# A change to a kernel

A Trainium2 kernel in raw Bass. Each change is traced through the code before it is run; then its result is given, and at the end why.

## The inputs

From the reference program:

~~~python
D_MODEL = 1024
BATCH = 1
SEQ = 256
DEPTH = 2
N_MIXERS = 2
N_A = (DEPTH + 1) // 2
N_B = DEPTH // 2
LRU_WIDTH = D_MODEL
N_LRU_BLOCKS = 4
LRU_BLOCK = LRU_WIDTH // N_LRU_BLOCKS
CONV_WIDTH = 4
LRU_C = 8.0
A_MIN = 0.9
A_MAX = 0.999
HEAD_DIM = 64
N_HEADS = D_MODEL // HEAD_DIM
Q_BLOCK = 128
D_FF = int(math.ceil(8 * D_MODEL / 3 / 256)) * 256
RMS_EPS = 1e-6
DEPTH_2 = 1
MOBA_HEADS = 8
MOBA_HEAD_DIM = 64
MOBA_WIDTH = MOBA_HEADS * MOBA_HEAD_DIM
MOBA_BLOCK = 256
MOBA_TOPK = 3
MOBA_QCHUNK = 128
HGRN_HEADS = 4
HGRN_KDIM = 128
HGRN_VDIM = 128
HGRN_WIDTH = HGRN_HEADS * HGRN_VDIM
HGRN_CHUNK = 64
LOG_DECAY_MASK = -1e4
EXP_CLIP = 30.0
REL_BUCKETS = 32
REL_MAX_DIST = 2048
PLE_DIM = 256
NEG_INF = -1e30
IN_COLS = (MOBA_WIDTH,) * 4 + (HGRN_HEADS * HGRN_KDIM,) * 2 + (HGRN_WIDTH,) * 2 + (D_MODEL,) * 2
IN_WIDTH = sum(IN_COLS)
_drawn_inputs = setup_inputs
def setup_inputs(seed=0):
    out = dict(first_inputs(seed))
    for name, value in second_inputs(seed + 1).items():
        if name != "x":
            out[name + "_2"] = value
    return out
def setup_inputs(seed=0):
    import zlib
    import numpy as np
    out = dict(_drawn_inputs(seed))
    spreads = {}
    factors = {'lru_gate_b': 8.0,
     'q_norm_gain_2': 8.0,
     'k_norm_gain_2': 8.0,
     'hgrn_out_gain_2': 4.085,
     'rel_bias_2': 5.824}
    for name, (base, spread) in spreads.items():
        noise = np.random.default_rng([zlib.crc32(name.encode()), seed]).standard_normal(out[name].shape)
        drawn = base * np.exp(spread * noise) if base else spread * noise
        out[name] = jnp.asarray(drawn.astype(out[name].dtype))
    for name, factor in factors.items():
        out[name] = (out[name] * factor).astype(out[name].dtype)
    return out
~~~

## The kernel

This version passes the check below. Parts that the changes do not touch are left out, as marked.

~~~python
import math
from contextlib import ExitStack
import concourse.bass as bass
from concourse import mybir
F32 = mybir.dt.float32
F32R = mybir.dt.float32r
U32 = mybir.dt.uint32
ALU = mybir.AluOpType
ACT = mybir.ActivationFunctionType
P = 128
S = 256
D = 1024
DT = D // P
FF = 2816
PAIR = 2 * S
CHUNK = 2048
HALF = CHUNK // 2
RAWS = 4
RING = 3
AHEAD = 2
WIDE = 512
# ... lines 22 to 45 left out
ROWS_A = (("mix_norm", 16), ("ffn_norm", 16), ("final_norm", 8), ("b_in", 16), ("conv_w", 32),
# ... lines 47 to 54 left out
N_A = sum(n for _, n in ROWS_A)
N_B = sum(n for _, n in ROWS_B)
# ... lines 57 to 71 left out
def unit_bank(b0, q, a):
    return 4 + a if q == 2 else (b0 + 2 * q + a) % 4
X_BANKS = (6, 7, 4, 5)
# ... lines 75 to 82 stand in the diff
def parts_done(c, n):
    return n if c == 0 else 2 * c + 2 + n
def landed(c):
# ... lines 86 to 97 left out
def build(nc, t, out):
    ctx = ExitStack()
    with ctx:
        def sb(name, shape, dt=F32):
            return ctx.enter_context(nc.sbuf_tensor(name, shape, dt))
        def sem(name):
            return ctx.enter_context(nc.semaphore(name))
        raw = sb("raw", [P, RAWS, CHUNK])
        whi = sb("whi", [P, RING, CHUNK], F32R)
        wlo = sb("wlo", [P, RING, CHUNK], F32R)
        const = sb("const", [P, CONST["suffix"]])
        h = sb("h", [P, 2, D])
        xboth = sb("xboth", [P, 2, DT, S], F32R)
# ... lines 111 to 116 left out
        par = sb("par", [P, N_A + N_B])
# ... lines 118 to 126 left out
        rc = over("rc", 17, [P, 4, PAIR])
# ... lines 128 to 136 left out
        ple_hi = over("ple_hi", 8, [P, 4, WIDE], F32R)
        ple_lo = over("ple_lo", 18, [P, 4, WIDE], F32R)
        p_tok = over("p_tok", 26, [P, 2, S])
        phi = over("phi", 28, [P, 2, S], F32R)
        plo = over("plo", 30, [P, 2, S], F32R)
        ple = [ple_first, over("ple_second", 76, [P, 2, WIDE])]
# ... lines 143 to 202 left out
        mhi = over("mhi", 12, [P, DT, S], F32R)
        mlo = over("mlo", 34, [P, DT, S], F32R)
        bank = [ctx.enter_context(nc.psum_tensor(f"bank{n}", [P, PAIR], F32)) for n in range(8)]
# ... lines 206 to 217 left out
        edge = diag[:, 0, 0:24].rearrange("p (t f) -> p t f", f=DT)
# ... lines 219 to 221 left out
        s_x = [sem(f"x_in{n}") for n in range(2)]
        s_ident, s_gain, s_par, s_const, s_p, s_relb = map(
            sem, ("ident_in", "gain_in", "par_in", "const_in", "p_in", "relb_in"))
        raw_full = [[sem(f"raw_full{n}_{half}") for half in range(2)] for n in range(RAWS)]
        hi_done, lo_dve = map(sem, ("hi_done", "lo_dve"))
        chunk_done = sem("chunk_done")
        banks_read = sem("banks_read")
        gain_t, gain_done, par_t, par_done, bkt_done, bkt_out, bias_in, p_t, p_hi, p_lo = map(
            sem, ("gain_t", "gain_done", "par_t", "par_done", "bkt_done", "bkt_out", "bias_in", "p_t", "p_hi",
                  "p_lo"))
        xt_mm, x_hi, x_lo, sq_ready, ms_ready, sd_ready, rt_ready, tok_ready, mean_ready, rs_ready, h2_ready = map(
            sem, ("xt_mm", "x_hi", "x_lo", "sq_ready", "ms_ready", "sd_ready", "rt_ready", "tok_ready",
                  "mean_ready", "rs_ready", "h2_ready"))
        s_ple = [sem(f"ple_in{n}") for n in range(2)]
        ple_hi_done, ple_lo_done, ple_mm, ple_read, ple_act = map(
            sem, ("ple_hi_done", "ple_lo_done", "ple_mm", "ple_read", "ple_act"))
        bout_in, fgain_in, hg_ready = map(sem, ("bout_in", "fgain_in", "hg_ready"))
        sp_abs, tap_ready, rc_hi, rc_lo, sq_dve = map(
            sem, ("sp_abs", "tap_ready", "rc_hi", "rc_lo", "sq_dve"))
        first_t, first_hi, first_lo = map(sem, ("first_t", "first_hi", "first_lo"))
        w_first = [sem(f"w_first{n}") for n in range(4)]
        bias_rows = sem("bias_rows")
        bias_added = sem("bias_added")
        warm_ready = sem("warm_ready")
        sd_first, rt_first, x_scaled = map(sem, ("sd_first", "rt_first", "x_scaled"))
        s_turned, x_turned = map(sem, ("turned_masks_in", "x_turned"))
        lru_const, gate_mm, gate_read, a_ready, mult_ready, y_ready, y_hi, y_lo = map(
            sem, ("lru_const", "gate_mm", "gate_read", "a_ready", "mult_ready", "y_ready", "y_hi", "y_lo"))
        xt_blocks, xt_pool, xt_act = map(sem, ("xt_blocks", "xt_pool", "xt_act"))
        sig_ready, gt_blocks, gt_turned, gt_moved, g_hi, g_lo, acc_mm, acc_read = map(
            sem, ("sig_ready", "gt_blocks", "gt_turned", "gt_moved", "g_hi", "g_lo", "acc_mm", "acc_read"))
        z_mm, z_read, past_ready, w_ready, w_turned, w_pool, w_act, pv_mm, o_hi, o_lo = map(
            sem, ("z_mm", "z_read", "past_ready", "w_ready", "w_turned", "w_pool", "w_act", "pv_mm", "o_hi", "o_lo"))
        msq, msq_hi, msq_lo, mss, msd, mn_ready, mean_in = map(
            sem, ("msq", "msq_hi", "msq_lo", "mss", "msd", "mn_ready", "mean_in"))
        sc_mm, nm_ready, p_exp, p_ready, p_turned, p_pool, p_act, mpv_mm, mpv_read = map(
            sem, ("sc_mm", "nm_ready", "p_exp", "p_ready", "p_turned", "p_pool", "p_act",
                  "mpv_mm", "mpv_read"))
        gate_sig, ya_ready, ya_hi, ya_lo = map(sem, ("gate_sig", "ya_ready", "ya_hi", "ya_lo"))
        f_in, f_ready, k_sig, lv_sub, lv_exp, lv_ready, lv_mm, lv_read, lv_zero = map(
            sem, ("f_in", "f_ready", "k_sig", "lv_sub", "lv_exp", "lv_ready", "lv_mm", "lv_read", "lv_zero"))
        yo_mm, yo_sq, yo_sq_lo, yo_mean, yo_sd, yo_read, yb_ready, yb_hi, yb_lo = map(
            sem, ("yo_mm", "yo_sq", "yo_sq_lo", "yo_mean", "yo_sd", "yo_read", "yb_ready", "yb_hi", "yb_lo"))
        mt_mm, m_ready, m_hi, m_lo, pg_mm, pg_sig, fin_ready, y_out = map(
            sem, ("mt_mm", "m_ready", "m_hi", "m_lo", "pg_mm", "pg_sig", "fin_ready", "y_out"))
        dve_own, act_own = sem("dve_own"), sem("act_own")
# ... lines 268 to 284 left out
        def _(sp):
            def tiles(c, n):
                return raw[:, c % RAWS, :].rearrange("p (k n) -> p k n", n=n)
            def load(c, dst, src):
                half = dst.shape[1] // 2
                for part in range(2):
                    if c >= RAWS:
                        sp.wait_ge(lo_dve, parts_done(c - RAWS, (part + 1) * parts(c - RAWS) // 2))
                    rows = slice(part * half, (part + 1) * half)
                    sp.dma_start(dst[:, rows], src[:, rows]).then_inc(raw_full[c % RAWS][part], 16)
# ... lines 295 to 298 left out
            def gates(name, n):
                c = STAGES[name][0]
                for g in range(2):
                    sp.wait_ge(lo_dve, parts_done(c - RAWS, (g + 1) * parts(c - RAWS) // 2))
                    sp.dma_start(raw[:, c % RAWS, g * HALF:(g + 1) * HALF].rearrange("p (k n) -> p k n", n=S),
                                 w_gate[n][:, g]).then_inc(raw_full[c % RAWS][g], 16)
            def ffn(layer):
                c0 = STAGES[f"ffn_in{layer}"][0]
                for c in range(2 * FFN_PAIRS):
                    for part in range(2):
                        sp.wait_ge(lo_dve, parts_done(c0 + c - RAWS, part + 1))
                        rows = slice(2 * part, 2 * part + 2)
# ... lines 311 to 327 left out
                for c in range(FFN_PAIRS):
                    for part in range(2):
                        n, k = divmod(4 * c + 2 * part, 2 * FFN_PAIRS)
                        sp.wait_ge(lo_dve, parts_done(c0 + c - RAWS, part + 1))
# ... lines 332 to 338 left out
            for n in range(4):
                sp.dma_start(tiles(0, S)[:, 2 * n:2 * n + 2, :], w_in[4][:, 2 * n:2 * n + 2, :]).then_inc(w_first[n], 16)
            rows = (
# ... lines 342 to 381 left out
            for j in range(3):
                cols = slice(j // 2 * WIDE, (j // 2 + 1) * WIDE)
                sp.wait_ge(fin_ready, j + 1)
                sp.dma_start(out_v[:, j % 2, cols], h[:, j % 2, cols]).then_inc(y_out, 16)
            for half in range(2):
                cols = slice(WIDE + half * S, WIDE + (half + 1) * S)
# ... lines 388 to 390 left out
        @block.tensor
        def _(pe):
            def chunk_ready(i, c):
                part_ready(c, parts(c))
            def part_ready(c, n):
                pe.wait_ge(hi_done, parts_done(c, n))
                pe.wait_ge(lo_dve, parts_done(c, n))
            def product(dst, slot, w0, hi, lo, start, stop, shared=False):
                wh, wl = whi[:, slot, w0:w0 + P], wlo[:, slot, w0:w0 + P]
                nc.tensor.matmul(dst, wh, hi, start=start, stop=False, skip_group_check=shared)
                nc.tensor.matmul(dst, wh, lo, start=False, stop=False, skip_group_check=shared)
                return nc.tensor.matmul(dst, wl, hi, start=False, stop=stop, skip_group_check=shared)
            def product_tok(dst, slot, w0, hi, lo, start, stop):
                wh, wl = whi[:, slot, w0:w0 + S], wlo[:, slot, w0:w0 + S]
                nc.tensor.matmul(dst, hi, wh, start=start, stop=False)
                nc.tensor.matmul(dst, lo, wh, start=False, stop=False)
                return nc.tensor.matmul(dst, hi, wl, start=False, stop=stop)
            def columns_part(c, b, hi, lo, k0, k1, ready, count, k_tiles=DT, cols=S):
# ... lines 409 to 411 left out
                for k in range(k0, k1):
                    if k % (k_tiles // parts(c)) == 0:
                        part_ready(c, k // (k_tiles // parts(c)) + 1)
                    if k % 2 == 0:
# ... lines 416 to 422 stand in the diff
                    last.then_inc(chunk_done, 1)
            def columns_planes(c, b):
                for m in range(2):
                    dst = bank[(b + m) % 4]
                    pe.wait_ge(banks_read, b + m + 1)
                    for k in range(DT):
                        if m == 0 and k % (DT // 2) == 0:
                            part_ready(c, k // (DT // 2) + 1)
                        w0 = k * S + m * P
                        nc.tensor.matmul(dst[:, :].rearrange("p (x n) -> p x n", x=2), whi[:, c % RING, w0:w0 + P],
                                         xboth[:, :, k, :], start=k == 0, stop=False, skip_group_check=True)
                        last = nc.tensor.matmul(dst[:, 0:S], wlo[:, c % RING, w0:w0 + P], xhi[:, k, :],
                                                start=False, stop=k == DT - 1, skip_group_check=True)
                last.then_inc(chunk_done, 1)
            def columns_first(c, b, hi, lo, ready, count, k_tiles=DT, cols=S):
                columns_part(c, b, hi, lo, 0, k_tiles, ready, count, k_tiles, cols)
            def columns(i, c, b, hi, lo, k_tiles=DT, cols=S, tok=False, between=None, after=2):
                part_ready(c, 1)
                for q in range(cols // S):
                    pe.wait_ge(banks_read, at(i, 4, b + q + 1))
                    dst = bank[(b + q) % 4]
                    for m in range(2):
                        for k in range(k_tiles):
# ... lines 446 to 451 left out
                            if tok:
                                last = product_tok(d, c % RING, k * cols, hi[:, k, m * P:(m + 1) * P],
                                                   lo[:, k, m * P:(m + 1) * P], **ends)
                            else:
                                last = product(d, c % RING, k * cols + q * S + m * P, hi[:, k, :],
                                               lo[:, k, :], **ends)
                last.then_inc(chunk_done, 1)
            def product_wide(dst, slot, k, hi, lo, start, stop):
                wh, wl = (w[:, slot, k * WIDE:(k + 1) * WIDE] for w in (whi, wlo))
                nc.tensor.matmul(dst, hi, wh, start=start, stop=False)
                nc.tensor.matmul(dst, hi, wl, start=False, stop=False)
# ... lines 463 to 496 left out
            def outputs_wide(name, hi, lo, ready, xn, between={}):
                c0, _, b0 = STAGES[name]
                def part(c, k0, k1):
# ... lines 500 to 505 left out
                    for k in range(k0, k1):
# ... lines 507 to 511 left out
                        for a in range(2):
                            last = product_wide(bank[(b0 + 2 * n + a) % 4][:, :], (c0 + c) % RING, k,
                                                hi[:, kk, a * P:(a + 1) * P], lo[:, kk, a * P:(a + 1) * P],
                                                kk == 0, kk == DT - 1)
# ... lines 516 to 532 left out
                pe.wait_ge(ready, count)
                transposes(xn, 2)
                transposes(xn, 3)
# ... lines 536 to 543 stand in the diff
                            pe.wait_ge(x_scaled, 2 * a + f0 // WIDE + 1)
                        last = nc.tensor.transpose(bank[FIRST_BANKS[j][m]][:, m * S + a * P:m * S + (a + 1) * P],
                                                   scaled[:, a, f0:f0 + P], ident)
                        if a and j == 0 and m == 0:
                            last.then_inc(first_t, 1)
                    if a:
                        last.then_inc(chunk_done, 1)
            def p_transposes():
                pe.wait_ge(s_p, 16)
                for m in range(2):
                    for a in range(2):
# ... lines 555 to 570 stand in the diff
            p_transposes()
# ... lines 572 to 585 stand in the diff
                nc.tensor.transpose(bank[5][:, N_A:N_A + N_B], prow[0:N_B, 1, :], ident[0:N_B, 0:N_B])\
                    .then_inc(par_t, 1)
            def gates(name, n0):
                c = STAGES[name][0]
                chunk_ready(None, c)
                for q in range(4):
# ... lines 592 to 596 left out
                    for m in range(2):
                        for k in range(2):
                            last = product(bank[4 + q][:, m * S:(m + 1) * S], c % RING,
                                           (2 * q + k) * S + m * P, rchi[:, 2 * n + k, :],
# ... lines 601 to 607 stand in the diff
            columns_part(c0, b0, xhi, xlo, 2, 4, x_lo, 0)
            parameters()
            columns_part(c0, b0, xhi, xlo, 4, DT, x_lo, 0)
# ... lines 611 to 614 left out
            pe.wait_ge(ple_act, 3)
# ... lines 616 to 623 left out
            def ffn(layer):
                c0, _, b0 = STAGES[f"ffn_in{layer}"]
                xn = 1 + 2 * layer
                for p, (q, r) in enumerate(IN_ORDER):
# ... lines 628 to 631 left out
                    for k in range(4):
# ... lines 633 to 637 left out
                        for a in range(2):
                            last = product_wide(bank[unit_bank(b0, q, a)][:, :], (c0 + p) % RING, k,
                                                xhi[:, kk, a * P:(a + 1) * P], xlo[:, kk, a * P:(a + 1) * P],
                                                kk == 0, kk == DT - 1)
# ... lines 642 to 755 left out
            def level(j):
# ... lines 757 to 765 left out
                for n in range(HGRN_HEADS):
# ... lines 767 to 775 left out
                    else:
                        late = q[:, n * S:(n + 1) * S].rearrange("p (b t) -> p b t", t=2 * m)[:, :, m:]
# ... lines 778 to 868 left out
            def gate_part(c, a, k0, k1):
                n, r = OUT_ORDER[c]
                for k in range(k0, k1):
# ... lines 872 to 874 left out
                    last = product_wide(bank[(b0 + 2 * n + a) % 4][:, :], (c0 + c) % RING, k,
                                        xhi[:, kk, a * P:(a + 1) * P], xlo[:, kk, a * P:(a + 1) * P],
                                        kk == 0, kk == DT - 1)
                return last
            def gate_half(c, half):
                dst = bank[6 + half][:, 0:S]
                for k in range(4):
                    kk = 4 * OUT_ORDER[c][1] + k
                    xh, xl = xhi[:, kk, P:], xlo[:, kk, P:]
                    wh, wl = (w[:, (c0 + c) % RING, k * WIDE + half * S:k * WIDE + (half + 1) * S] for w in (whi, wlo))
                    nc.tensor.matmul(dst, xh, wh, start=kk == 0, stop=False)
                    nc.tensor.matmul(dst, xh, wl, start=False, stop=False)
                    last = nc.tensor.matmul(dst, xl, wh, start=False, stop=kk == DT - 1)
                return last
            for c in range(4):
# ... lines 890 to 902 left out
                        last.then_inc(pg_mm, 1)
                last.then_inc(chunk_done, 1)
                if c == 0:
# ... lines 906 to 911 stand in the diff
                nc.gpsimd.tensor_copy(bucket_bias[:, first:end], relb[:, b:b + 1].broadcast_to([8, end - first]))
            nc.gpsimd.tensor_copy(bucket_bias[:, S - 16:S], relb[:, 0:16][:, ::-1]).then_inc(bkt_done, 1)
            pool.wait_ge(hi_done, parts_done(6, 2))
            for c in (7, 8, 9):
                pool.wait_ge(chunk_done, c - RING + 5)
                for n in range(2):
                    part = slice(n * HALF, (n + 1) * HALF)
                    pool.wait_ge(raw_full[c % RAWS][n], landed(c))
                    nc.gpsimd.tensor_copy(whi[:, c % RING, part], raw[:, c % RAWS, part]).then_inc(hi_done, 1)
            def x_moves(xn, half):
                pool.wait_ge(xt_blocks, XT_BLOCKS[xn, half])
                for i in range(2):
                    rows = slice(32 * i, 32 * i + 32)
                    for f in range(4):
                        dst = x_part[xn % 2][32 * f:32 * f + 32].rearrange("p k (a n) -> p k a n", n=P)
                        last = nc.gpsimd.tensor_copy(dst[:, :, :, rows], x_blocks[xn % 2][rows, :, f])
# ... lines 928 to 949 left out
            for layer in range(2):
                x_moves(1 + 2 * layer, 1)
                for q in range(FFN_PAIRS):
# ... lines 953 to 955 left out
                    for i in range(2):
                        rows = slice(32 * i, 32 * i + 32)
# ... lines 958 to 982 left out
        def _(act):
# ... lines 984 to 988 left out
            def split_part(c, n):
                width = CHUNK // parts(c)
                part = slice(n * width, (n + 1) * width)
                if c == 0:
                    act.wait_ge(w_first[n], 16)
                else:
                    act.wait_ge(raw_full[c % RAWS][n], landed(c))
                nc.scalar.activation(whi[:, c % RING, part], raw[:, c % RAWS, part], ACT.Copy).then_inc(hi_done, 1)
            def split(c):
                if c >= RING:
                    act.wait_ge(chunk_done, c - RING + 5)
# ... lines 1000 to 1011 left out
            def x_moves(xn, half):
                act.wait_ge(xt_blocks, XT_BLOCKS[xn, half])
                for i in range(2, 4):
                    rows = slice(32 * i, 32 * i + 32)
# ... lines 1016 to 1019 left out
            def norm_hi(xn, j):
# ... lines 1021 to 1032 left out
                else:
                    src = [bank[FIRST_BANKS[j][m] if xn == 0 else X_BANKS[j]] for m in range(2)]
# ... lines 1035 to 1061 left out
            act.dma_start(const[:, 0:P], t["consts"][:, 0:P]).then_inc(s_ident, 16)
            act.dma_start(prow[0:16, 0, :], t["mix_norm"].rearrange("l (t p) -> (l t) p", p=P))\
                .then_inc(s_gain, 16)
# ... lines 1065 to 1075 stand in the diff
                .then_inc(sd_first, 1)
            act.wait_ge(s_x[1], 16)
            act.wait_ge(sq_ready, 1)
            nc.scalar.activation(sq[:, :], h[:, 1, :], ACT.Square, accum_out=stat[:, 1:2]).then_inc(sq_ready, 1)
            act.wait_ge(sq_ready, 2)
            act.sem_inc(sq_ready, 1)
            act.sem_inc(sq_ready, 1)
            nc.scalar.activation(stat[:, 7:8], stat[:, 1:2], ACT.Sqrt, scale=1.0 / D, bias=eps).then_inc(sd_ready, 1)
            split_part(0, 0)
# ... lines 1085 to 1098 stand in the diff
            def decay_constants():
                nc.scalar.preload_act_table_set("natural_log_exp_and_others")
                link(nc.scalar.activation(sp_a, par[:, COL["lam"]:COL["lam"] + 8], ACT.Abs))
                link(nc.scalar.activation(sp_a, sp_a, ACT.Exp, scale=-1.0))
                nc.scalar.activation(lb_b, lb_a, ACT.Exp)
                nc.scalar.activation(sp_a, sp_a, ACT.Ln, bias=1.0).then_inc(sp_abs, 1)
            def last_tap(j):
                act.wait_ge(chunk_done, STAGES["rec"][0] + j + 5)
# ... lines 1107 to 1113 stand in the diff
            def rec_hi(j):
                act.wait_ge(banks_read, STAGES["rec"][2] + j + 5)
                nc.scalar.activation(pair(rchi, j), rc[:, j, :], ACT.Copy).then_inc(rc_hi, 1)
            def gate_sigmoids(name, n0):
                for q in range(4):
# ... lines 1119 to 1123 left out
                    for m in range(2):
                        cols = slice(m * S, (m + 1) * S)
                        f = COL["gate_b"] + DT * (q // 2) + 2 * n + m
                        ins = nc.scalar.activation((rg, ig)[q // 2][:, n, cols], bank[4 + q][:, cols],
                                                   ACT.Sigmoid, bias=par[:, f:f + 1])
                    ins.then_inc(gate_read, 1)
            def gate_decay(n0):
                act.wait_ge(lru_const, 1)
                act.wait_ge(gate_read, 2 * n0 + 4)
                for f in range(2 * n0, 2 * n0 + 4):
                    cols = slice(f % 2 * S, (f % 2 + 1) * S)
                    nc.scalar.activation(av[:, f // 2, cols], rg[:, f // 2, cols], ACT.Exp,
                                         scale=nc8[:, f:f + 1]).then_inc(a_ready, 1)
                for f in range(2 * n0, 2 * n0 + 4):
                    cols = slice(f % 2 * S, (f % 2 + 1) * S)
# ... lines 1139 to 1146 left out
            def branch_gelu(c, j):
                act.wait_ge(chunk_done, c + 5)
                for m in range(2):
                    cols = slice(m * S, (m + 1) * S)
                    f = COL["b_in"] + 2 * j + m
                    ins = nc.scalar.activation(gel[:, j, cols], bank[j][:, cols], ACT.Gelu_apprx_tanh,
                                               bias=par[:, f:f + 1])
                ins.then_inc(banks_read, 1)
            def y_hi_of(n):
                act.wait_ge(y_ready, n + 1)
                nc.scalar.activation(pair(yhi, n), rc[:, n, :], ACT.Copy).then_inc(y_hi, 1)
# ... lines 1158 to 1186 left out
            act.wait_ge(hi_done, parts_done(9, 2))
# ... lines 1188 to 1206 left out
            act.wait_ge(chunk_done, c0 + 2 + AHEAD - RING + 5)
# ... lines 1208 to 1212 left out
            def ffn(layer):
# ... lines 1214 to 1224 left out
                def gate_hi(q):
# ... lines 1226 to 1228 left out
                    for i in range(2, 4):
                        rows = slice(32 * i, 32 * i + 32)
# ... lines 1231 to 1238 left out
                for p in range(2 * FFN_PAIRS):
# ... lines 1240 to 1243 left out
                    if p == 1:
                        act.wait_ge(chunk_done, c0 + p + AHEAD - RING + 5)
# ... lines 1246 to 1380 left out
            def moba_exp(g):
                act.wait_ge(nm_ready, g + 1)
                for n in range(4):
                    for m, (s0, s1) in enumerate(((P, 384), (0, P))):
                        col = 2 * n + m
# ... lines 1386 to 1518 left out
        def _(dve):
# ... lines 1520 to 1526 left out
            def split_part(c, n):
                width = CHUNK // parts(c)
                part = slice(n * width, (n + 1) * width)
                dve.wait_ge(hi_done, parts_done(c, n + 1))
                nc.vector.tensor_tensor(wlo[:, c % RING, part], raw[:, c % RAWS, part],
                                        whi[:, c % RING, part].bitcast(F32), ALU.subtract).then_inc(lo_dve, 1)
# ... lines 1533 to 1542 left out
            def col(name, n=0):
                return par[:, COL[name] + n:COL[name] + n + 1]
            def norm_lo(xn, j):
# ... lines 1546 to 1554 left out
                if xn == 5:
                    nc.vector.tensor_tensor(pair(xlo, j), src[0][:, :], pair(xhi, j).bitcast(F32),
                                            ALU.subtract).then_inc(x_lo, 1)
# ... lines 1558 to 1604 left out
            def x_turn(xn, half):
                cols = slice(half * WIDE, (half + 1) * WIDE)
# ... lines 1607 to 1632 left out
            def scale_tokens(a):
                for half in range(2):
                    cols = slice(half * WIDE, (half + 1) * WIDE)
                    nc.vector.tensor_scalar(scaled[:, a, cols], h[:, a, cols], tok(0, a), None, ALU.mult).then_inc(x_scaled, 1)
            nc.vector.memset(eps, EPS)
# ... lines 1638 to 1667 stand in the diff
                dve.wait_ge(x_lo, j + 1)
                dve.sem_inc(banks_read, 1)
            split(1)
            dve.wait_ge(par_t, 1)
            link(nc.vector.tensor_copy(par[:, 16:], bank[5][:, 16:N_A + N_B]))
            link(nc.vector.tensor_tensor(lb_a, par[:, COL["lb"]:COL["lb"] + 4],
                                         par[:, COL["lb"]:COL["lb"] + 4], ALU.subtract))
            b_rec = par[:, COL["b_in"] + DT:COL["b_in"] + 2 * DT]
            taps = [par[:, COL["conv_w"] + n * DT:COL["conv_w"] + (n + 1) * DT] for n in range(4)]
# ... lines 1677 to 1685 left out
            link(nc.vector.tensor_tensor(conv_bias, conv_bias, par[:, COL["conv_b"]:COL["conv_b"] + DT],
                                         ALU.add))
            nc.vector.tensor_scalar(q_gain, col("q_gain"), 0.125, None, ALU.mult).then_inc(par_done, 1)
            split(2)
            def lru_constants():
                lam = par[:, COL["lam"]:COL["lam"] + 8]
# ... lines 1692 to 1696 left out
            def bound_constants():
                link(nc.vector.reciprocal(lb_a, lb_b))
                link(nc.vector.tensor_tensor(lb_a, lb_a, lb_b, ALU.mult))
                link(nc.vector.tensor_tensor(lbv, lb_a, lb_a, ALU.subtract))
                nc.vector.tensor_scalar(omlb, lbv, -1.0, 1.0, ALU.mult, ALU.add)
            def convolve(j):
                dve.wait_ge(chunk_done, STAGES["rec"][0] + j + 5)
                dve.wait_ge(tap_ready, j + 1)
                first = rc[:, j, :].rearrange("p (m n) -> p m n", m=2)[:, :, 0:3]
                before = [mark(nc.vector.tensor_tensor(
                    first, first, edge[:, :, 2 * j:2 * j + 2].rearrange("p t f -> p f t"), ALU.add))] * 2
                for tap in (2, 1, 0):
                    marks = []
                    for m in range(2):
                        f = 2 * j + m
                        late = 3 - tap
# ... lines 1713 to 1719 stand in the diff
                        else:
                            marks.append(mark(ins))
                    before = marks
                dve.wait_ge(dve_own, marks[0])
            def conv_lo(j):
                dve.wait_ge(rc_hi, j + 1)
                nc.vector.tensor_tensor(pair(rclo, j), rc[:, j, :], pair(rchi, j).bitcast(F32),
                                        ALU.subtract).then_inc(rc_lo, 1)
            def gated_input(n):
                dve.wait_ge(gate_read, 4 * (n // 2) + 3 + n % 2)
                link(nc.vector.tensor_tensor(ig[:, n, :], ig[:, n, :], rc[:, n, :], ALU.mult))
# ... lines 1731 to 1734 left out
            def split_alone(c, *halves):
                dve.wait_ge(chunk_done, c - RING + 5)
                for n in halves or range(2):
                    part = slice(n * HALF, (n + 1) * HALF)
                    dve.wait_ge(raw_full[c % RAWS][n], landed(c))
                    nc.vector.tensor_copy(whi[:, c % RING, part], raw[:, c % RAWS, part]).then_inc(hi_done, 1)
                    split_part(c, n)
            def scan(n):
                dve.wait_ge(mult_ready, n + 1)
                link(nc.vector.tensor_tensor(rg[:, n, :], rg[:, n, :], ig[:, n, :], ALU.mult))
                for m in range(2):
                    cols = slice(m * S, (m + 1) * S)
# ... lines 1747 to 1749 left out
            def output(n):
                dve.wait_ge(banks_read, STAGES["branch_a"][2] + n + 5)
                nc.vector.tensor_tensor(rc[:, n, :], gel[:, n, :], ig[:, n, :], ALU.mult).then_inc(y_ready, 1)
            def output_lo(n):
                dve.wait_ge(y_hi, n + 1)
                nc.vector.tensor_tensor(pair(ylo, n), rc[:, n, :], pair(yhi, n).bitcast(F32),
                                        ALU.subtract).then_inc(y_lo, 1)
# ... lines 1757 to 1813 left out
            def ffn(layer):
# ... lines 1815 to 1849 left out
                def gate_lo(q):
                    dve.wait_ge(g_hi, FFN_PAIRS * layer + q + 1)
                    nc.vector.tensor_tensor(glo[:, q, :], turned[q % 2].rearrange("p m n -> p (m n)"), ghi[:, q, :].bitcast(F32),
                                            ALU.subtract).then_inc(g_lo, 1)
# ... lines 1854 to 1926 left out
            def outputs(g):
                dve.wait_ge(o_hi, g + 1)
                nc.vector.tensor_tensor(olo[:, g, :], bank[4][:, :], ohi[:, g, :].bitcast(F32),
                                        ALU.subtract).then_inc(o_lo, 1)
# ... lines 1931 to 1990 left out
            def head_square_lo(kind):
                dve.wait_ge(msq_hi, kind + 1)
                nc.vector.tensor_tensor(square_lo[kind][:, :], (e_even, qe)[kind][:, :],
                                        square_hi[kind][:, :].bitcast(F32), ALU.subtract).then_inc(msq_lo, 1)
# ... lines 1995 to 2053 left out
            def level_start(j):
# ... lines 2055 to 2060 left out
                nc.vector.tensor_tensor(e[:, :].rearrange("p (b t) -> p b t", t=2 * m), v, mid,
                                        ALU.subtract).then_inc(lv_sub, 1)
            def level_factors(j):
# ... lines 2064 to 2067 left out
                if LEVELS[j] == P:
                    def half(x, a):
                        return x.rearrange("p (h a n) -> p h a n", a=2, n=P)[:, :, a, :]
                    pairs = [(half(qe[:, :], 1), half(whole(qb), 1), half(e[:, :], 1)),
                             (half(ke[:, :], 0), half(whole(kb), 0), half(e[:, :], 0))]
                else:
                    m = LEVELS[j]
                    def late(x):
# ... lines 2076 to 2079 left out
                    pairs = [(late(qe[:, :]), late(whole(qb)), late(e[:, :]))]
                    for dst, tokens in ((both[:, :, :, 0:m], slice(0, P)), (both[:, :, :, m:], slice(S - 1, P - 1, -1))):
                        rows = slice(0, m) if tokens.step is None else slice(m, 2 * m)
# ... lines 2083 to 2113 left out
            for c in range(24):
# ... lines 2115 to 2194 left out
                if c == 23:
                    for n in range(2):
                        dve.wait_ge(ya_ready, n + 1)
                        dve.wait_ge(ya_hi, n + 1)
                        nc.vector.tensor_tensor(pair(yalo, n), ya[:, n, :], pair(yahi, n).bitcast(F32),
                                                ALU.subtract).then_inc(ya_lo, 1)
# ... lines 2201 to 2203 left out
            for n in range(2):
                cols = slice(n * PAIR, (n + 1) * PAIR)
                dve.wait_ge(yo_sq, 2 * n + 2)
                nc.vector.tensor_tensor(out_sq_lo[:, cols], e_even[:, cols], out_sq_hi[:, cols].bitcast(F32),
                                        ALU.subtract).then_inc(yo_sq_lo, 1)
# ... lines 2209 to 2228 left out
            for n in range(2):
# ... lines 2230 to 2232 left out
                nc.vector.tensor_tensor(pair(yblo, n), ke[:, cols], pair(ybhi, n).bitcast(F32),
                                        ALU.subtract).then_inc(yb_lo, 1)
# ... lines 2235 to 2237 left out
            def mixed_lo(n):
                dve.wait_ge(m_hi, n + 1)
                nc.vector.tensor_tensor(pair(mlo, n), bank[4 + n][:, :], pair(mhi, n).bitcast(F32),
                                        ALU.subtract).then_inc(m_lo, 1)
# ... lines 2242 to 2288 left out
def constants():
# ... lines 2290 to 2305 left out
    for n, m in enumerate(LEVELS[1:-1]):
        late = np.arange(P)[np.arange(P) // m % 2 == 1][None, :]
# ... lines 2308 to 2335 left out
~~~

## The check

Each version is built for the chip and then run in the instruction-level simulator with its race detector on. The run must end, and the outputs must be finite and agree with the reference within bounds. A version can fail by a data race, a semaphore race, a deadlock, NaN or inf, wrong values, a read of memory that it has not written, or a refusal by the build. The simulator fills memory that was never written with NaN and refuses most reads of bytes that still belong to an earlier tile. The race detector takes semaphore waits and drains, with what follows from them, as order. Queue order serves between TensorE's matmuls and transposes, except in the row-tile case below; on another engine it does not order a compute instruction's write after an earlier compute instruction's read, whatever the distance. It also counts as data races, when nothing orders them, two engines on one PSUM bank and 32-partition quadrant, reads included; two matmuls from different row tiles of one tiling mode into one bank and quadrant; and two Pool instructions in which different Q7 cores both read or both write the same 16 partitions, the cores being counted from each operand's start partition. A wait on an engine's compute instruction covers its earlier compute instructions. Most reads of SBUF or PSUM bytes last written under another tensor's name are refused, padding included.

## Change 1, to the kernel above

~~~diff
--- before.py
+++ after.py
@@ -75,8 +75,9 @@
 XT_BLOCKS = {(1, 1): 1, (2, 0): 2, (3, 1): 3, (4, 0): 4}
 XT_BANKS = {key: n + 1 for n, key in enumerate(
     (xn, j) for xn in range(1, 6) for j in range(4) if (xn, j // 2) not in XT_BLOCKS)}
-FIRST_BANKS = ((5, 7), (1, 1), (2, 2), (3, 3))
-PLE_BANKS = ((4, 6), (0, 4))
+FIRST_BANKS = ((5, 3), (1, 1), (2, 2), (6, 6))
+PLE_BANKS = ((4, 6), (7, 0))
+REC_BANKS = (4, 1, 2, 3)
 ACC_BANKS = ((6, 7), (4, 5))
 def parts(c):
     return 4 if c == 0 else 2
@@ -416,7 +417,7 @@
                         pe.wait_ge(ready, count + k // 2 + 1)
                     for q in range(cols // S):
                         for m in range(2):
-                            last = product(bank[(b + q) % 4][:, m * S:(m + 1) * S], c % RING,
+                            last = product(bank[(b + q) % 4 if c else REC_BANKS[0]][:, m * S:(m + 1) * S], c % RING,
                                            k * cols + q * S + m * P, hi[:, k, :], lo[:, k, :],
                                            k == 0 and m == 0, k == k_tiles - 1, True)
                 if k1 == k_tiles:
@@ -536,8 +537,10 @@
             def keep_clock(n):
                 for _ in range(n):
                     nc.tensor.matmul(bank[5][:, 0:P], rs[:, 0:P], rs[:, 0:P], start=True, stop=True)
-            def first_transposes(a):
-                for j in range(4):
+            def first_transposes(a, *pairs):
+                for j in pairs:
+                    if j == 3 and a == 0:
+                        pe.wait_ge(ple_act, 1)
                     for m in range(2):
                         f0 = (2 * j + m) * P
                         if f0 % WIDE == 0:
@@ -555,16 +558,31 @@
                         last = nc.tensor.transpose(bank[1][:, m * S + a * P:m * S + (a + 1) * P],
                                                    p_tok[:, a, m * P:(m + 1) * P], ident)
                 last.then_inc(p_t, 1)
-            def ple_products(n, *tiles):
+            def ple_products(n, k, x, w, tiles=(0, 1), start=False, stop=False):
+                for a in tiles:
+                    last = nc.tensor.matmul(bank[PLE_BANKS[n][a]][:, :], x[:, k, a * P:(a + 1) * P], w[:, 2 * n + k, :],
+                                            start=start, stop=stop)
+                return last
+            def ple_first_half():
+                pe.wait_ge(p_hi, 1)
                 for k in range(2):
-                    pe.wait_ge(ple_lo_done, 2 * n + k + 1)
-                    wh, wl = ple_hi[:, 2 * n + k, :], ple_lo[:, 2 * n + k, :]
-                    for a in tiles:
-                        dst, rows = bank[PLE_BANKS[n][a]][:, :], slice(a * P, (a + 1) * P)
-                        nc.tensor.matmul(dst, phi[:, k, rows], wh, start=k == 0, stop=False)
-                        nc.tensor.matmul(dst, phi[:, k, rows], wl, start=False, stop=False)
-                        last = nc.tensor.matmul(dst, plo[:, k, rows], wh, start=False, stop=k == 1)
+                    pe.wait_ge(ple_hi_done, k + 1)
+                    ple_products(0, k, phi, ple_hi, start=k == 0)
+                pe.wait_ge(p_lo, 1)
+                for k in range(2):
+                    ple_products(0, k, plo, ple_hi)
+                for k in range(2):
+                    pe.wait_ge(ple_lo_done, k + 1)
+                    last = ple_products(0, k, phi, ple_lo, stop=k == 1)
                 last.then_inc(ple_mm, 1)
+            def ple_second_half(k, tiles):
+                pe.wait_ge(ple_hi_done, 3 + k)
+                ple_products(1, k, phi, ple_hi, tiles, start=k == 0)
+                ple_products(1, k, plo, ple_hi, tiles)
+                pe.wait_ge(ple_lo_done, 3 + k)
+                last = ple_products(1, k, phi, ple_lo, tiles, stop=k == 1)
+                if k:
+                    last.then_inc(ple_mm, 1)
             pe.wait_ge(warm_ready, 1)
             keep_clock(7)
             pe.wait_ge(s_ident, 16)
@@ -572,14 +590,15 @@
             pe.wait_ge(s_gain, 16)
             nc.tensor.transpose(bank[2][:, 0:16], prow[0:16, 0, :], ident[0:16, 0:16]).then_inc(gain_t, 1)
             keep_clock(3)
-            pe.wait_ge(p_lo, 1)
-            ple_products(0, 0, 1)
-            ple_products(1, 0)
+            ple_first_half()
+            ple_second_half(0, (0, 1))
             pe.wait_ge(gain_done, 1)
-            first_transposes(0)
-            first_transposes(1)
-            pe.wait_ge(ple_read, 1)
-            ple_products(1, 1)
+            first_transposes(0, 0, 1, 2)
+            ple_second_half(1, (0,))
+            first_transposes(1, 0, 1, 2)
+            first_transposes(0, 3)
+            first_transposes(1, 3)
+            ple_second_half(1, (1,))
             def parameters():
                 pe.wait_ge(s_par, 16 * 14)
                 nc.tensor.transpose(bank[5][:, 0:N_A], prow[0:N_A, 0, :], ident[0:N_A, 0:N_A])
@@ -601,7 +620,7 @@
                                            rclo[:, 2 * n + k, :], k == 0, k == 1)
                     last.then_inc(gate_mm if q < 3 else chunk_done, 1)
             c0, _, b0 = STAGES["rec"]
-            pe.wait_ge(ple_act, 1)
+            pe.wait_ge(ple_read, 1)
             columns_part(c0, b0, xhi, xlo, 0, 1, first_lo, 0)
             pe.wait_ge(x_lo, 1)
             columns_part(c0, b0, xhi, xlo, 1, 2, x_lo, 0)
@@ -906,6 +925,9 @@
                     late_transposes(5, banks_read, b0 + 4)
         @block.gpsimd
         def _(pool):
+            pool.wait_ge(hi_done, 1)
+            nc.gpsimd.tensor_tensor(wlo[:, 0, 0:CHUNK // 4], raw[:, 0, 0:CHUNK // 4], whi[:, 0, 0:CHUNK // 4].bitcast(F32),
+                                    ALU.subtract).then_inc(lo_dve, 1)
             pool.wait_ge(s_relb, 16)
             nc.gpsimd.memset(bucket_bias[:, S:], MASKED)
             for b, first, end in bucket_runs():
@@ -1065,11 +1087,14 @@
             nc.scalar.preload_act_table_set("sqrt_and_others")
             act.wait_ge(p_t, 1)
             nc.scalar.activation(phi[:, :, :].rearrange("p a n -> p (a n)"), bank[1][:, :], ACT.Copy).then_inc(p_hi, 1)
-            for n in range(4):
+            def ple_split(n):
                 act.wait_ge(s_ple[n // 2], 16)
                 nc.scalar.activation(ple_hi[:, n, :], ple_raw[:, n, :], ACT.Copy).then_inc(ple_hi_done, 1)
+            for n in range(3):
+                ple_split(n)
             act.wait_ge(s_x[0], 16)
             nc.scalar.activation(sq[:, 0:WIDE], h[:, 0, 0:WIDE], ACT.Square, accum_out=stat[:, 0:1]).then_inc(sq_ready, 1)
+            ple_split(3)
             act.wait_ge(ms_ready, 1)
             act.wait_ge(sq_dve, 1)
             nc.scalar.activation(stat[:, 6:7], stat[:, 2:3], ACT.Sqrt, scale=1.0 / D, bias=stat[:, 4:5])\
@@ -1085,14 +1110,14 @@
             def ple_copy(n, a, count):
                 act.wait_ge(ple_mm, count)
                 nc.scalar.activation(ple[n][:, a, :], bank[PLE_BANKS[n][a]][:, :], ACT.Copy).then_inc(ple_act, 1)
-            ple_copy(1, 0, 2)
+            ple_copy(0, 1, 1)
             act.wait_ge(gain_done, 1)
             for j in range(4):
                 norm_hi(0, j)
                 if j < 3:
                     split_part(0, j + 1)
             split(1)
-            ple_copy(0, 1, 1)
+            ple_copy(1, 0, 2)
             ple_copy(1, 1, 3)
             split(2)
             act.wait_ge(par_done, 1)
@@ -1107,7 +1132,7 @@
                 for m in range(2):
                     f = 2 * j + m
                     tap = COL["conv_w"] + 3 * DT + f
-                    ins = nc.scalar.activation(rc[:, j, m * S:(m + 1) * S], bank[j][:, m * S:(m + 1) * S],
+                    ins = nc.scalar.activation(rc[:, j, m * S:(m + 1) * S], bank[REC_BANKS[j]][:, m * S:(m + 1) * S],
                                                ACT.Identity, bias=conv_bias[:, f:f + 1],
                                                scale=par[:, tap:tap + 1])
                 ins.then_inc(tap_ready, 1)
@@ -1638,30 +1663,35 @@
             nc.vector.memset(rs[:, 0:P], 1.0).then_inc(warm_ready, 1)
             dve.wait_ge(p_hi, 1)
             nc.vector.tensor_tensor(whole(plo), bank[1][:, :], whole(phi).bitcast(F32), ALU.subtract).then_inc(p_lo, 1)
-            for n in range(4):
+            def ple_split(n):
                 dve.wait_ge(ple_hi_done, n + 1)
                 nc.vector.tensor_tensor(ple_lo[:, n, :], ple_raw[:, n, :], ple_hi[:, n, :].bitcast(F32), ALU.subtract)\
                     .then_inc(ple_lo_done, 1)
+            ple_split(0)
+            ple_split(1)
+            dve.wait_ge(gain_t, 1)
+            nc.vector.tensor_copy(par[:, 0:16], bank[2][:, 0:16]).then_inc(gain_done, 1)
             dve.wait_ge(s_x[0], 16)
             nc.vector.tensor_tensor_reduce(out=xg[:, 0, :], in0=h[:, 0, WIDE:], in1=h[:, 0, WIDE:], scale=1.0, scalar=0.0,
                                            op0=ALU.mult, op1=ALU.add, accum_out=stat[:, 2:3]).then_inc(sq_dve, 1)
             dve.wait_ge(sq_ready, 1)
             nc.vector.tensor_scalar(stat[:, 4:5], stat[:, 0:1], 1.0 / D, EPS, ALU.mult, ALU.add).then_inc(ms_ready, 1)
+            ple_split(2)
             dve.wait_ge(sd_first, 1)
             nc.vector.reciprocal(stat[:, 8:9], stat[:, 6:7]).then_inc(rt_first, 1)
             dve.wait_ge(rt_first, 1)
             scale_tokens(0)
-            dve.wait_ge(gain_t, 1)
-            nc.vector.tensor_copy(par[:, 0:16], bank[2][:, 0:16]).then_inc(gain_done, 1)
-            dve.wait_ge(ple_mm, 1)
-            nc.vector.tensor_copy(ple[0][:, 0, :], bank[PLE_BANKS[0][0]][:, :]).then_inc(ple_read, 1)
+            ple_split(3)
             dve.wait_ge(sd_ready, 1)
             nc.vector.reciprocal(stat[:, 9:10], stat[:, 7:8]).then_inc(rt_ready, 1)
             dve.wait_ge(rt_ready, 1)
             scale_tokens(1)
-            split_part(0, 0)
+            dve.wait_ge(ple_mm, 1)
+            nc.vector.tensor_copy(ple[0][:, 0, :], bank[PLE_BANKS[0][0]][:, :]).then_inc(ple_read, 1)
             dve.wait_ge(gain_done, 1)
             for j in range(4):
+                if j == 1:
+                    dve.wait_ge(lo_dve, 1)
                 norm_lo(0, j)
                 if j < 3:
                     split_part(0, j + 1)
@@ -1713,7 +1743,7 @@
                         dst = rc[:, j, m * S + late:(m + 1) * S]
                         dve.wait_ge(dve_own, before[m])
                         ins = nc.vector.scalar_tensor_tensor(
-                            out=dst, in0=bank[j][:, m * S:(m + 1) * S - late], scalar=col("conv_w", tap * DT + f),
+                            out=dst, in0=bank[REC_BANKS[j]][:, m * S:(m + 1) * S - late], scalar=col("conv_w", tap * DT + f),
                             in1=dst, op0=ALU.mult, op1=ALU.add)
                         if tap == 0 and m == 1:
                             ins.then_inc(banks_read, 1)
~~~

### Trace

1. Hunks in order.
   - `FIRST_BANKS` becomes ((5,3),(1,1),(2,2),(6,6)), `PLE_BANKS` becomes ((4,6),(7,0)), and `REC_BANKS` = (4,1,2,3) is new.
   - `columns_part`: chunk 0 writes bank 4 instead of bank 0.
   - `first_transposes(a, *pairs)`: pair 3 with a = 0 waits `ple_act` 1.
   - PLE products: split into `ple_first_half` and `ple_second_half`, waiting on `p_hi`, `p_lo`, `ple_hi_done`, `ple_lo_done`.
   - TensorE's opening order is rearranged, and the wait before the first `rec` chunk becomes `ple_read` 1.
   - Pool: a new subtract writes `wlo[:, 0, 0:512]` and increments `lo_dve`.
   - ScalarE: `ple_split(3)` moves after the Square; `ple_copy(0, 1, 1)` and `ple_copy(1, 0, 2)` change places; `last_tap` reads `REC_BANKS[j]`.
   - VectorE: the PLE splits are spread out, the gain copy moves earlier, the `ple[0]` copy moves later, `split_part(0, 0)` is removed, and `if j == 1: dve.wait_ge(lo_dve, 1)` is added. `convolve` reads `REC_BANKS[j]`.

2. Is the old content of each first bank read before TensorE overwrites it? Bank 1 held the p transposes, read by ScalarE (`p_hi`) and VectorE (`p_lo`); `ple_first_half` waits on both, ahead of pair 1. Bank 2 held the gains; `pe.wait_ge(gain_done, 1)` stands before the transposes. Bank 5 had only TensorE's own `keep_clock` writes. Bank 6 held PLE (0,1): its copy `ple_copy(0, 1, 1)` gives the first `ple_act`, and the pair 3 wait takes exactly that. Bank 3 has no earlier user in the printed lines. These are covered.

3. Does bank 4 clear before chunk 0 accumulates there? PLE (0,0) is in bank 4 and is read by VectorE: `bank[PLE_BANKS[0][0]]` then `.then_inc(ple_read, 1)`. TensorE waits `ple_read` 1 before `columns_part(c0, b0, ..., 0, 1, ...)`. The readers `last_tap(0)` and `convolve(0)` use `REC_BANKS[0]` = 4. For j = 1, 2, 3 the table equals j, matching `(b + q) % 4` if b0 = 0, as the old `bank[j]` readers imply. Agreement holds.

4. Do the PLE accumulations survive interleaving? Tile 0 of half 1 is in bank 7 and tile 1 in bank 0. `ple_second_half(0, (0, 1))` starts both with `start=k == 0` on `phi` × `ple_hi`; the later products use start=False. Between its two calls TensorE writes banks 5, 3, 1, 2 and, for bank 0, also 6. None is 7 or 0, so no start clears their bits. The first half finishes bank 4 and 6 with `stop=k == 1`. `ple_mm` runs 1 (first half), 2 (bank 7), 3 (bank 0), matching `ple_copy(0,1,1)`, `ple_copy(1,0,2)`, `ple_copy(1,1,3)`. Bank 0 is released by `pe.wait_ge(ple_act, 3)` after the chunk; the lines directly around it are left out.

5. Can the new order cycle? ScalarE does three splits, the Square, split 3, then waits `ms_ready` and `sq_dve`. VectorE reaches those after splits 0 and 1 and the gain copy, which needs `gain_t`; TensorE issues that transpose before `ple_first_half`. VectorE split 2 needs `ple_hi_done` 3, issued before the Square; split 3 needs 4, issued before ScalarE's `ms_ready` wait. TensorE's `ple_second_half(1, (0,))` needs `ple_lo_done` 4, which VectorE gives after `scale_tokens(0)`. TensorE's pair 3 needs `ple_act` 1, which ScalarE gives after `ple_mm` 1 and its Sqrt. No engine waits back on a later step here.

6. Is the Pool subtract legal and its input ready? All operands are SBUF fp32-sized; the output is F32R as in VectorE's version. It waits `hi_done` 1, set by ScalarE's `split_part(0, 0)`, which itself waited `w_first[0]`; so both raw and `whi` are settled. Each Q7 core keeps to its own 16 partitions.

7. Which increments can meet `lo_dve`? `parts_done(0, n)` is n, so the passing program had VectorE give 1, 2, 3, 4 for chunk 0 parts 0 to 3, all on one engine in order. Now part 0's increment comes from Pool and parts 1 to 3 from VectorE. TensorE's `part_ready(0, 1)` is `pe.wait_ge(lo_dve, 1)` and must mean that part 0 is written. Does anything put Pool's increment before VectorE's first?

8. The VectorE loop by hand. Trip j = 0: no `lo_dve` wait; `norm_lo(0, 0)`; then j < 3, so `split_part(0, 1)`, which waits `hi_done` 2 and increments `lo_dve`. Trip j = 1: only now `dve.wait_ge(lo_dve, 1)`; then `norm_lo(0, 1)` and `split_part(0, 2)`. Trip j = 2: `split_part(0, 3)`. Trip j = 3: norm only. So the added wait comes after VectorE's own first increment of the semaphore and can be satisfied by it. It does not place Pool first.

9. Is there another order? `hi_done` 2 comes from ScalarE's `split_part(0, 1)`, which waits for `w_first[1]` and follows `norm_hi(0, 0)` in the queue; the printed lines there await nothing from Pool. Pool's only condition is `hi_done` 1. Inside `norm_lo` and `norm_hi` some lines are left out, but Pool's subtract signals solely through `lo_dve`, and no printed wait between these points needs it. ScalarE's `hi_done` 1 precedes both increments without ordering them against each other.

10. Consequence with numbers. If Pool is slow, VectorE's part 1 raises `lo_dve` to 1. TensorE passes `part_ready(0, 1)` and reads `wlo` slot 0, columns 0 to 511, while Pool may still write them; nothing else guards that read. The same count serves `gates("gates_a", 0)`, which loads chunk 4 and where part 0 needs `parts_done(0, 2)` = 2: VectorE's parts 1 and 2 could supply it while Pool still reads raw slot 0. The Trainium skill on the architecture says the engines run in parallel and synchronise only by semaphores, so a slower Pool is a possible schedule. In the likely timing Pool finishes first, since ScalarE has a PLE copy, a norm and a split to do before VectorE's part 1 may start, so values would probably be right; that is not an order.

11. Weighing. The bank moves, PLE counts and waits close. The remaining fault is in waits on `lo_dve`, ≥ 1 and step 10's ≥ 2 among them, that Pool's increment or VectorE's can help to reach, with the VectorE guard one split too late. The underlying data race on `wlo` is the same fault seen from memory, but the ambiguous increment itself exists on every schedule and is met at the wait. The forecast is a semaphore race on `lo_dve`.

Verdict before the run: it fails with a semaphore race (chance of passing: 6 in 100).

### Result

The version failed with a semaphore race.

~~~text
SemaphoreRace: DVE (I-7907) increments semaphore 117:lo_dve from 1 to 2 and is not ordered after PE (I-892)'s wait for it >= 1, which can be met by Pool (I-5886) (incremented it to 1) and also by this update: on hardware the wait may pass after either.
~~~

## Trying a fix

Step 8 found this fault: DVE's I-7907, likely `split_part(0, 1)`, adds to 117:lo_dve without ordering after Pool's I-5886, so PE I-892's wait for 1 is ambiguous. The guard must precede VectorE's first increment; `j == 0` does that.

~~~diff
--- before.py
+++ after.py
@@ -1691,5 +1691,5 @@
             dve.wait_ge(gain_done, 1)
             for j in range(4):
-                if j == 1:
+                if j == 0:
                     dve.wait_ge(lo_dve, 1)
                 norm_lo(0, j)
~~~

Every VectorE increment of `lo_dve` now follows Pool's, so a count of 1 means part 0 and a count of 2 includes it; the load of chunk 4 in `gates("gates_a", 0)` is covered too. Pool needs only `hi_done` 1, which ScalarE gives before `norm_hi(0, 0)`, so no cycle appears. The counts stay as they were. The remaining risk is a second fault from the moved PLE splits or banks at left-out lines, which weighs moderately. Chance of passing: 82 in 100.

The patched version passed the check.

The pass confirms that `lo_dve` has no race with the guard at `j == 0`, and that no second fault shows; the patched version was not run on a chip. It cures the fault, and Pool keeps its subtract. It gives up the overlap of VectorE's `norm_lo(0, 0)` with that subtract. A wait between `norm_lo(0, 0)` and `split_part(0, 1)` would keep it, but that place was not tried.

## Why change 1 failed

For a wait for at least a count, an increment that the wait did not count is safe when it is ordered after the wait, or after the increments that the wait counted. VectorE's increment was ordered after neither TensorE's wait nor Pool's increment. In the passing kernel VectorE's own `split_part(0, 0)` came first, so one engine gave every chunk 0 count in order.

Results on a chip could be wrong too (not run): with a late Pool, TensorE could read `wlo` columns before they are written.

The trace in hindsight. Step 8 decided it, and step 7 rightly set one producer before against two after. In step 10, `parts_done(0, 2)` = 2 recounts; the patched version removes both hazards named there, on `wlo` and on raw slot 0.

Step 4 has one false remark. It lists "banks 5, 3, 1, 2 and, for bank 0, also 6" and says "None is 7 or 0". Between bank 0's two calls `ple_second_half(1, (0,))` also writes bank 7. Bank 0 itself is untouched, so the conclusion stands.

Step 3 inferred b0 = 0 from the old `bank[j]` readers, since the lines that fill `STAGES` are left out; steps 4 and 9 met left-out lines and said so. The patched version keeps the bank moves and the PLE order and passes, which settles those doubts for the check.

To carry over. When part of a counted job moves to another engine but keeps the same semaphore, check each wait for a count that either engine's increment can supply. Each increment that such a wait does not count must be ordered after that wait or after the increments that it counts; here a guard before VectorE's first increment gives the second of these orders.
